# A change to a kernel

A Trainium2 kernel in raw Bass. Each change is traced through the code before it is run; then its result is given, and at the end why.

## The inputs

From the reference program:

~~~python
D_MODEL = 1024
BATCH = 1
SEQ = 256
DEPTH = 1
N_HEADS_A = 8
N_KV_HEADS_A = 2
HEAD_DIM_A = 64
IDX_HEADS = 8
IDX_DIM = 64
TOPK_MAX = 256
Q_BLOCK = 128
CONV_CH = 512
CONV_WIDTH = 31
N_MEM = 256
MEM_HEADS = 4
MEM_HEAD_DIM = 128
N_BRANCHES = 3
N_GROUPS = 4
EXPERTS_PER_GROUP = 8
N_EXPERTS = N_GROUPS * EXPERTS_PER_GROUP
TOP_K_INNER = 2
D_FF_EXPERT = 256
ROPE_THETA = 10000.0
EPS = 1e-6
SPLIT_SIZES = (
    N_HEADS_A * HEAD_DIM_A,
    N_KV_HEADS_A * HEAD_DIM_A,
    N_KV_HEADS_A * HEAD_DIM_A,
    IDX_HEADS * IDX_DIM,
    IDX_DIM,
    IDX_HEADS,
    2 * CONV_CH,
    MEM_HEADS * MEM_HEAD_DIM,
    N_BRANCHES * D_MODEL,
)
IN_COLS = sum(SPLIT_SIZES)
DEPTH_2 = 2
HEAD_DIM = 64
MIX_WIDTH = D_MODEL
ATT_Q_HEADS = (MIX_WIDTH // 2) // HEAD_DIM
ATT_KV_HEADS = 2
ATT_GROUP = ATT_Q_HEADS // ATT_KV_HEADS
ATT_WIDTH = ATT_Q_HEADS * HEAD_DIM
ATT_KV_WIDTH = ATT_KV_HEADS * HEAD_DIM
WINDOW = 128
BLOCK = 128
RWKV_HEADS = (MIX_WIDTH // 4) // HEAD_DIM
N_MOD = 9
def setup_inputs(seed=0):
    out = dict(first_inputs(seed))
    for name, value in second_inputs(seed + 1).items():
        if name != "x":
            out[name + "_2"] = value
    return out
def setup_inputs(seed=0):
    import zlib
    import numpy as np
    out = dict(_drawn_inputs(seed))
    spreads = {}
    factors = {'b_gate': 8.0,
     'ln_b': 4.933,
     'g_mem': 3.443,
     'g_qm': 8.0,
     'g_km': 3.572,
     'b_re': 8.0,
     'att_q_gain_2': 7.604,
     'att_k_gain_2': 7.569,
     'att_sinks_2': 12.271,
     'rwkv_w_w2_2': 8.0,
     'rwkv_a0_2': 3.63,
     'rwkv_a_w2_2': 4.054,
     'rwkv_k_k_2': 2.67,
     'rwkv_gn_w_2': 3.482,
     'rwkv_gn_b_2': 21.868}
    for name, (base, spread) in spreads.items():
        noise = np.random.default_rng([zlib.crc32(name.encode()), seed]).standard_normal(out[name].shape)
        drawn = base * np.exp(spread * noise) if base else spread * noise
        out[name] = __import__('jax').numpy.asarray(drawn.astype(out[name].dtype))
    for name, factor in factors.items():
        out[name] = (out[name] * factor).astype(out[name].dtype)
    return out
~~~

## The kernel

This version passes the check below. Parts that the changes do not touch are left out, as marked.

~~~python
import math
from contextlib import ExitStack
import numpy as np
import concourse.bass as bass
from concourse import mybir
P = 128
D = 1024
KD = D // P
T = 256
NT = T // P
EPS = 1e-6
NEG = -1e30
# ... lines 13 to 20 left out
TAPS = 31
LAYERS = 2
D_FF = 2816
CHUNK = 64
SLOTS = 6
# ... lines 26 to 31 left out
def _constants():
    eye = np.eye(P, dtype=np.float32)
    ones = np.ones((P, P), np.float32)
    p = np.arange(P)
    half = (p[:, None] // 64 == p[None, :] // 64).astype(np.float32)
    rot = np.zeros((P, P), np.float32)
    for m in range(P):
        if m % 64 < 32:
            rot[m + 32, m] = -1.0
        else:
            rot[m - 32, m] = 1.0
    dup0 = (p[:, None] == p[None, :] % 64).astype(np.float32)
    dup1 = (p[:, None] == 64 + p[None, :] % 64).astype(np.float32)
    inv = np.float32(10000.0) ** (-np.arange(32, dtype=np.float32) / np.float32(32))
    ang = np.arange(T, dtype=np.float32)[None, :] * inv[p % 32][:, None].astype(np.float32)
    cos, sin = np.cos(ang).astype(np.float32), np.sin(ang).astype(np.float32)
# ... lines 48 to 57 left out
        blk = p[:, None] // (2 * m) == p[None, :] // (2 * m)
        levels.append((blk & (p[:, None] % (2 * m) < m) & (p[None, :] % (2 * m) >= m)).astype(np.float32))
    reset = np.tile((np.arange(T) % CHUNK != 0).astype(np.float32), (P, 1))
    small = np.zeros((P, 8), np.float32)
# ... lines 62 to 68 stand in the diff
    for name, v in parts.items():
        where[name] = (at, v.shape[1])
        at += v.shape[1]
    return np.ascontiguousarray(np.concatenate(list(parts.values()), axis=1)), where
ROWS_1 = [("g_mix", 8), ("g_mem", 8), ("g_ffn", 8), ("b_gate", 24), ("conv_b", 4), ("ln_g", 4),
          ("ln_b", 4), ("g_qa", 1), ("g_ka", 1), ("g_idx_k", 1), ("g_qm", 1), ("g_km", 1), ("c_2", 8)]
ROWS_2 = [("g_ffn1_2", 8), ("g_mix_2", 8), ("g_ffn2_2", 8), ("att_q_gain_2", 1), ("att_k_gain_2", 1),
# ... lines 76 to 82 stand in the diff
    "read_by_act": "ScalarE has read one and written what came of it",
    "read_by_dve": "VectorE has read one and written what came of it",
# ... lines 85 to 91 stand in the diff
    "att_pT": "transposed probabilities", "oa_ready": "sparse attention output", "om_ready": "memory attention output",
    "swa_ready": "window attention output", "ob_ready": "conv branch output", "router_exp": "the router's exponentials",
    "silu_ready": "silu of a gate block", "praw_ready": "RWKV projections", "lora_in": "low-rank inputs",
    "sw_ready": "decay and rate sigmoids", "kk_sq": "squares of the removal key", "att_sq": "squares of q and k",
    "w_ready": "decay products", "sconv_in": "short conv inputs", "m1_ready": "first half of a doubling",
    "r_ready": "a chunk's right-hand side", "yc_sq": "squares of the centred output",
    "kdup_ready": "keys on both partition halves",
    **{f"hi{x}_ready": "the high part of slab x of a unit" for x in range(3)},
    "h_high": "the high part of a chunk of the normalised residual",
    **{f"lo{x}_ready": "the low part of slab x of a unit, and so the slab is free" for x in range(3)},
    "h_split": "both parts of a chunk of the normalised residual",
    "dve_step": "a step of its own chains", "hn": "a chunk of the normalised residual",
    "memh": "a chunk of the normalised memory", "memh_all": "all of it, its source is free",
    "rs_used": "the reciprocal norms are used", "ki_normed": "index key, normed", "idx_roped": "index queries and key",
    "qka_normed": "queries and key, normed", "rl_used": "rectified logits are used", "qa_roped": "queries, rotated",
    "ka_roped": "key, rotated", "dsa_mask": "the mask of selected keys", "qkm_normed": "memory queries and keys, normed",
    "conv_y": "convolution output", "att_max": "scaled scores and their maxima", "att_p": "probabilities",
    "yc_ready": "centred output", "yn_ready": "scaled output", "merged": "gated sum of the branches",
    "x_ready": "a chunk of the residual", "x_ready_pe": "the last residual", "router_max": "the groups' maximum",
    "router_top2": "the two best experts' logits", "comb_ready": "combine weights",
# ... lines 112 to 125 left out
        self.n, self.i, self.per, self.at = {}, None, {}, {}
# ... lines 127 to 132 left out
        self.i, self.per, self.at = i, per, dict(self.n)
# ... lines 134 to 140 left out
def build(nc, a, out, dbg=None):
# ... lines 142 to 145 left out
    _, CW = _constants()
    n_const = sum(w for _, w in CW.values())
    ctx = ExitStack()
    with ctx:
        def sb(name, shape):
            return ctx.enter_context(nc.sbuf_tensor(name, shape, F))
        S = {name: ctx.enter_context(nc.semaphore(name)) for name in SEMAPHORES}
        const = sb("const", [P, n_const])
        slab = [sb(f"slab{i}", [P, SLAB]) for i in range(SLOTS)]
        par1 = sb("par1", [P, sum(n for _, n in ROWS_1)])
        par2 = sb("par2", [P, LAYERS * sum(n for _, n in ROWS_2)])
        taps = sb("taps", [P, TAPS * 4])
        b_ada = sb("b_ada", [P, LAYERS * 72])
        ada = sb("ada", [P, LAYERS * 72])
        brow = sb("brow", [1, 52])
        bbc = sb("bbc", [P, 52])
        router = sb("router", [P, KD, 36])
        lora_wa = sb("lora_wa", [P, LAYERS, T])
        lora_g = sb("lora_g", [P, LAYERS, T])
        c_act = sb("c_act", [P, KD])
        modg = sb("modg", [P, LAYERS * 6, KD])
        xT = sb("xT", [P, KD, T])
# ... lines 168 to 178 stand in the diff
        region_n = 25700
        region_at = (nc.sbuf_base + 31) // 32 * 32
        region = sb("region", [P, region_n])
        bank = [ctx.enter_context(nc.psum_tensor(f"bank{i}", [P, 512], F)) for i in range(8)]
        def C(name, lo=0, hi=None):
            at, w = CW[name]
            return const[:, at + lo:at + (w if hi is None else hi)]
# ... lines 186 to 198 left out
        B1 = layout(0, qi=(4, T), ki=(T,), wi=(NT, 8), ka=(T,), kdup=(2, T), va=(NT, P), qa=(4, T),
                    u=(4, 30 + T), ug=(4, T), y=(4, T), qm=(4, T), km=(4, T), vm=(NT, 512),
                    memh=(8, T), gate=(24, T), oa=(4, T), score=(NT, T), pick=(NT, T), amask=(NT, T),
                    sc=(2, 512), pr=(2, 512), pT=(2, 512), tmp=(512,), tmp2=(512,))
        B1["om"], B1["ob"], B1["merged"] = B1["qi"], B1["ug"], B1["memh"]
        B1["rl"] = B1["sc"].rearrange("p a (b c) -> p a b c", b=2)
        xin = B1["gate"][:, 0:8, :].rearrange("p a b -> p (a b)").rearrange("p (t d) -> p t d", t=NT)
        memin = B1["gate"][:, 8:16, :].rearrange("p a b -> p (a b)").rearrange("p (t d) -> p t d", t=NT)
# ... lines 207 to 233 left out
        for n, name in enumerate(("sc", "pr", "pT")):
            B2[name] = region[:, decays + n * 1024:decays + (n + 1) * 1024].rearrange("p (a b) -> p a b", a=2)
        B2["th"], B2["yr"] = B2["R"], B2["cs"]
        def par_at(name, layer=None):
            spec, tile = (ROWS_1, par1) if layer is None else (ROWS_2, par2)
            at = 0 if layer is None else layer * sum(n for _, n in ROWS_2)
            for nm, n in spec:
                if nm == name:
                    return tile, at, n
                at += n
            raise KeyError(name)
        def col(name, j=0, layer=None):
            tile, at, _ = par_at(name, layer)
            return tile[:, at + j:at + j + 1]
        ROUTE = {}
        for nm, n in (("gpad", 16), ("epad", 48), ("list1", 8), ("list2", 8), ("lg", 36), ("g8", 8), ("e8", 8),
                      ("ngmax", 1), ("nv1", 1), ("gsum", 1), ("e21", 1), ("d", 1), ("w1", 1), ("w2", 1),
                      ("goh", 4), ("gneg", 4), ("ge", 4)):
            ROUTE[nm] = sum(k for _, k in ROUTE.values()), n
        rscratch = sb("rscratch", [P, NT, sum(k for _, k in ROUTE.values())])
# ... lines 254 to 264 stand in the diff
                    src = a[name][l]
                    if len(src.shape) == 2:
# ... lines 267 to 275 stand in the diff
            yield brow[0:1, 0:4], a["b_rg"]
            yield brow[0:1, 4:36], a["b_re"]
            yield brow[0:1, 36:52], a["att_sinks_2"].rearrange("(o l) h -> o (l h)", o=1)
            yield router[:, :, 0:4], a["w_rg"][0].rearrange("(k p) c -> p k c", p=P)
            yield router[:, :, 4:36], a["w_re"][0].rearrange("(k p) c -> p k c", p=P)
# ... lines 281 to 289 stand in the diff
        ring = []
        for_act, for_dve = [], []
        glu_starts = []
        block = ctx.enter_context(nc.Block())
        GROUPS = [(t, h) for t in range(NT) for h in (0, 1, 4, 5)]
        MEM_GROUPS = [(t, h) for t in range(NT) for h in (0, 2)]
# ... lines 296 to 300 left out
        @block.tensor
        def _(pe):
# ... lines 303 to 305 left out
            def mm(o, lhsT, rhs, start=False):
                return nc.tensor.matmul(o, lhsT, rhs, start=start, stop=True, skip_group_check=True)
            def product(consumer):
                n = len(ring)
                if n >= RING:
                    who, k = ring[n - RING]
                    pe.wait_ge(S["read_by_" + who], k)
                b = n % RING
                ring.append((consumer, sum(r == consumer for r, _ in ring) + 1))
                (for_act if consumer == "act" else for_dve).append(b)
                return bank[b]
# ... lines 317 to 329 left out
            def transpose(o, in_, last=None):
                k = in_.shape[0]
                return nc.tensor.transpose(o, in_, C("eye")[0:k, 0:k])
            def project(rhs, nblocks, consumer, kc=KD, k=16, first=None, per_slab=None):
                block = projection(rhs, nblocks, consumer, kc, k, first, per_slab)
                for b in range(nblocks):
                    block(b)
            def projection(rhs, nblocks, consumer, kc=KD, k=16, first=None, per_slab=None):
                per = per_slab or SLAB // (kc * P)
                here = {}
                def block(b):
# ... lines 341 to 352 left out
            def norm_sum(kc=KD):
                ps = product("act")
                for j in range(kc):
                    if j % 4 == 0:
                        pe.wait_ge(S["sq"], w("sq"))
                    m = mm(ps[:, 0:T], C("ones"), sq[:, j, :], j == 0)
                m.then_inc(S["for_act"], 1)
            def pair_sum(src, mat="half", consumer="act"):
                ps = product(consumer)
                n = src.shape[-1] if len(src.shape) == 2 else 2 * T
                mm(ps[:, 0:n], C(mat), src, True).then_inc(S["for_" + consumer], 1)
            def attention(groups, q, kdup, v, pr, pT, mem=False):
# ... lines 365 to 377 left out
                def turn(g):
# ... lines 379 to 384 left out
                    m.then_inc(S["for_act"], 1)
                def output(g):
# ... lines 387 to 400 left out
                    m.then_inc(S["for_act"], 1)
# ... lines 402 to 414 left out
            def glu_unit(u, moe):
                if moe:
                    pe.wait_ge(S["sel"], w("sel"))
                    mm(bank[2][:, 0:T], C("ones")[0:N_EXP, :], sel[0:N_EXP, u, :], True).then_inc(S["comb_done"], 1)
# ... lines 419 to 442 left out
            def glu(turns, tail, moe):
# ... lines 444 to 452 left out
                with pe.Fori(0, turns) as i:
# ... lines 454 to 457 left out
                    if moe:
                        pe.wait_ge(S["ada_done"], w("ada_done"))
                        for b in range(9):
                            m = mm(bank[3][:, b:b + 1], ada_acc[:, b * P:(b + 1) * P], C("ones")[:, 0:1], b == 0)
# ... lines 462 to 470 left out
                    glu_unit(u, moe)
                for n in range(at, n_slab[0]):
                    w(f"slab{n % SLOTS}_in", 16 if (n - at) % 3 == 2 else 32)
# ... lines 474 to 480 stand in the diff
                    for x in range(4):
# ... lines 482 to 495 stand in the diff
            for kc in range(KD):
                m = mm(ps[:, 0:T], s[:, kc, 0:P], hT[:, kc, :], kc == 0)
            m.then_inc(S["for_act"], 1)
            ps = product("act")
# ... lines 500 to 503 left out
            m.then_inc(S["for_act"], 1)
            used("for_act")
            def key_value():
                s = arrive().rearrange("p (k c) -> p k c", k=KD)
                ps = product("act")
                for kc in range(KD):
                    m = mm(ps[:, 0:T], s[:, kc, 0:P], hT[:, kc, :], kc == 0)
                m.then_inc(S["for_act"], 1)
                ps = product("act")
                for t in range(NT):
                    for kc in range(KD):
                        m = mm(ps[:, t * P:(t + 1) * P], hT[:, kc, t * P:(t + 1) * P], s[:, kc, P:2 * P],
                               t == 0 and kc == 0)
                m.then_inc(S["for_act"], 1)
# ... lines 518 to 523 stand in the diff
                pair_sum(B1["qi"][:, 2 * x:2 * x + 2, :], "rot", "dve")
            pe.wait_ge(S["ki_normed"], w("ki_normed"))
            pair_sum(B1["ki"], "rot", "dve")
            pe.wait_ge(S["qka_sq"], w("qka_sq"))
            pair_sum(sq[:, 1:3, :])
            pair_sum(sq[:, 3:5, :])
            pair_sum(sq[:, 5, :])
            pe.wait_ge(S["idx_roped"], w("idx_roped"))
            for t, h in GROUPS:
                r, wd = (h % 2) * 64, P * (t + 1)
                ps = product("act")
                for j in range(2):
                    m = mm(ps[:, j * wd:(j + 1) * wd], B1["qi"][r:r + 64, h // 2 + j, t * P:(t + 1) * P],
                           B1["ki"][r:r + 64, 0:wd], j == 0)
                m.then_inc(S["for_act"], 1)
            pe.wait_ge(S["qka_normed"], w("qka_normed"))
            for x in range(2):
                pair_sum(B1["qa"][:, 2 * x:2 * x + 2, :], "rot", "dve")
            pair_sum(B1["ka"], "rot", "dve")
# ... lines 543 to 551 left out
            for t in range(NT):
# ... lines 553 to 557 left out
                m.then_inc(S["for_act"], 1)
# ... lines 559 to 577 left out
            own = attention(GROUPS, B1["qa"], B1["kdup"], B1["va"], B1["pr"], B1["pT"])
            mem = attention(MEM_GROUPS, B1["qm"], B1["km"], B1["vm"], B1["pr"], B1["pT"], mem=True)
# ... lines 580 to 601 left out
            for i in range(KD):
                pe.wait_ge(S["hn"], w("hn"))
# ... lines 604 to 616 left out
            for l in range(LAYERS):
                for part in range(2):
# ... lines 619 to 632 left out
                    m.then_inc(S["for_act"], 1)
# ... lines 634 to 637 left out
                    m.then_inc(S["for_act"], 1)
# ... lines 639 to 642 left out
                    m.then_inc(S["for_act"], 1)
# ... lines 644 to 655 left out
                    for src in (V["pm"][:, 4:6, :], V["be"], V["kap"]):
# ... lines 657 to 660 left out
                        m.then_inc(S["for_act"], 1)
# ... lines 662 to 674 left out
                    for lev in range(6):
                        for g in range(2):
# ... lines 677 to 681 left out
                            m.then_inc(S["for_act"], 1)
# ... lines 683 to 704 left out
                    for c4 in range(T // CHUNK):
# ... lines 706 to 717 left out
                        m.then_inc(S["for_act"], 1)
# ... lines 719 to 759 left out
                    parts = [V["o"][:, j, :] for j in range(4)] + [V["yr"][:, j, :] for j in range(2)] \
# ... lines 761 to 786 left out
            for t in range(NT):
                for x in range(2):
# ... lines 789 to 792 left out
                    m.then_inc(S["for_act"], 1)
        @block.scalar
        def _(act):
# ... lines 796 to 800 left out
            def tables(name):
                if table[0] != name:
                    nc.scalar.preload_act_table_set(name)
                    table[0] = name
            LNEXP, SIG, SILU = "natural_log_exp_and_others", "sigmoid_and_others", "silu_and_others"
            def take():
                act.wait_ge(S["for_act"], w("for_act"))
                return bank[next(banks)]
            def read(ins):
                ins.then_inc(S["read_by_act"], 1)
                w("read_by_act")
            def link(ins):
                ins.then_inc(S["act_step"], 1)
                act.wait_ge(S["act_step"], w("act_step"))
            def evac(dst, src_cols=None, func=ACT.Copy, shape=None, **kw):
                ps = take()
                src = ps[:, 0:src_cols or T]
                if shape:
                    src = src.rearrange("p (a b) -> p a b", a=shape)
                read(nc.scalar.activation(dst, src, func, **kw))
            def rsqrt_of(ps_ap, dst, scale, bias, sem=None):
                n = ps_ap.shape[-1]
                if "rs" in w.n:
                    act.wait_ge(S["rs"], w.n["rs"])
                w("rs")
                ins = nc.scalar.activation(lnt[:, 0:n], ps_ap, ACT.Ln, scale=scale, bias=bias)
                read(ins)
                act.wait_ge(S["read_by_act"], w.n["read_by_act"])
                if "rs" in started:
                    act.wait_ge(S["rs_used"], w("rs_used"))
                started.add("rs")
                nc.scalar.activation(dst, lnt[:, 0:n], ACT.Exp, scale=-0.5).then_inc(S[sem], 1)
            def squares(src, dst=None):
                n = src.shape[1]
                for x in range(0, n, 4):
                    nc.scalar.activation(sq[:, x:x + 4, :], src[:, x:x + 4, :], ACT.Square)\
                        .then_inc(S["sq"], 1)
            def norm(src, own=False, scale=1.0 / D, glu_next=False):
                if not own:
                    for i in range(KD):
                        act.wait_ge(S["x_ready"], w("x_ready"))
                squares(src)
                at = split_first() if glu_next else None
                tables(LNEXP)
                rsqrt_of(take()[:, 0:T], rsB[:, 0:T], scale, C("small", 0, 1), "rs")
                if glu_next:
                    split_h()
                else:
                    w("hn", KD)
                return at
            def attention(groups, sc, pr, pT, o, mem=False, sink=None):
# ... lines 852 to 866 left out
                def turned(g):
# ... lines 868 to 870 left out
                    act.wait_ge(S["read_by_act"], w.n["read_by_act"])
                    act.sem_inc(S["att_pT"], 1)
                def output(g):
                    t, h = groups[g]
                    ps = take()
                    if mem:
                        dst = o[:, h:h + 2, t * P:(t + 1) * P]
                        src = ps[:, 0:2 * P]
                    else:
                        r = (h % 2) * 64
                        dst = o[r:r + 64, h // 2:h // 2 + 2, t * P:(t + 1) * P]
# ... lines 882 to 884 left out
            def attend(groups, sc, pr, pT, o, sem, **kw):
# ... lines 886 to 892 left out
                act.wait_ge(S["read_by_act"], w.n["read_by_act"])
                act.sem_inc(S[sem], 1)
            def split_high(x, slot, k):
                act.wait_ge(S[f"slab{slot}_in"], w(f"slab{slot}_in", k))
                nc.scalar.activation(w_hi[x][:, :], slab[slot][:, :], ACT.Copy).then_inc(S[f"hi{x}_ready"], 1)
# ... lines 898 to 904 left out
            def split_h():
                for j in range(KD):
                    act.wait_ge(S["hn"], w("hn"))
                    nc.scalar.activation(h_hi[:, j, :], hT[:, j, :], ACT.Copy).then_inc(S["h_high"], 1)
            def glu(at, turns, tail, moe):
# ... lines 910 to 938 left out
                half = turns // LAYERS
# ... lines 940 to 942 left out
                for l in range(LAYERS):
                    start = 1 if l == 0 else 0
                    k = half - 1 - start
                    with act.Fori(start, half - 1) as i:
                        w.enter(i - start if start else i, per)
                        unit(0, at + 3, True, (l, i, 1, i * 16 + 16 * half * l))
                        unit(1, at + 6, True, (l, i + 1, 0, i * 16 + 16 * half * l + 8))
                        w.leave(k)
# ... lines 951 to 977 stand in the diff
            read(nc.scalar.activation(B1["wi"], ps[:, 0:16].rearrange("p (a b) -> p a b", a=2), ACT.Copy,
                                      scale=8 ** -0.5))
            act.wait_ge(S["read_by_act"], w.n["read_by_act"])
            nc.scalar.activation(sq[:, 0, :], B1["ki"], ACT.Square).then_inc(S["ki_sq"], 1)
            evac(B1["ka"])
# ... lines 983 to 989 stand in the diff
            for x in range(3):
                n = 512 if x < 2 else T
                rsqrt_of(take()[:, 0:n], rsB[:, 0:n], 1.0 / 64, C("small", 0, 1), "rs")
            for g, (t, h) in enumerate(GROUPS):
                wd = P * (t + 1)
                ps = take()
                if g >= 2:
                    act.wait_ge(S["rl_used"], w("rl_used"))
                read(nc.scalar.activation(B1["rl"][:, g % 2, :, 0:wd],
                                          ps[:, 0:2 * wd].rearrange("p (a b) -> p a b", a=2), ACT.Relu,
                                          scale=64 ** -0.5))
                act.wait_ge(S["read_by_act"], w.n["read_by_act"])
                act.sem_inc(S["rl_ready"], 1)
            for c in range(4):
                evac(B1["u"][:, c, 30:30 + T])
            tables(SIG)
            for c in range(4):
                evac(B1["ug"][:, c, :], func=ACT.Sigmoid)
            act.wait_ge(S["read_by_act"], w.n["read_by_act"])
# ... lines 1009 to 1011 left out
            for c in range(4):
                evac(B1["qm"][:, c, :])
            tables(LNEXP)
            for c in range(4):
                evac(B1["km"][:, c, :])
            act.wait_ge(S["read_by_act"], w.n["read_by_act"])
            nc.scalar.activation(sq[:, 0:4, :], B1["qm"], ACT.Square)
            nc.scalar.activation(sq[:, 4:8, :], B1["km"], ACT.Square).then_inc(S["qkm_sq"], 1)
            for t in range(NT):
                evac(B1["vm"][:, t, :], 512)
            for x in range(4):
                rsqrt_of(take()[:, 0:512], rsB[:, 0:512], 1.0 / P, C("small", 0, 1), "rs")
            tables(SIG)
            act.wait_ge(S["memh_all"], w("memh_all"))
            for c in range(24 - GATES_LAST):
                evac(B1["gate"][:, c, :], func=ACT.Sigmoid, bias=col("b_gate", c))
            act.wait_ge(S["yc_ready"], w("yc_ready"))
            squares(B1["y"])
            for c in range(24 - GATES_LAST, 24):
                evac(B1["gate"][:, c, :], func=ACT.Sigmoid, bias=col("b_gate", c))
# ... lines 1032 to 1037 stand in the diff
            m.then_inc(S["ob_ready"], 1)
            tables(LNEXP)
            own = attention(GROUPS, B1["sc"], B1["pr"], B1["pT"], B1["oa"])
            mem = attention(MEM_GROUPS, B1["sc"], B1["pr"], B1["pT"], B1["om"], mem=True)
            both = [(own, g) for g in range(len(GROUPS))] + [(mem, g) for g in range(len(MEM_GROUPS))]
            for i in range(len(both) + 1):
                if i < len(both):
                    (exps, _, _), g = both[i]
                    exps(g)
                if i:
                    (_, turned, output), g = both[i - 1]
                    turned(g)
                    output(g)
                if i == len(GROUPS) or i == len(both):
                    act.wait_ge(S["read_by_act"], w.n["read_by_act"])
                    act.sem_inc(S["oa_ready" if i == len(GROUPS) else "om_ready"], 1)
            at = norm(xT, glu_next=True)
# ... lines 1055 to 1065 left out
            for l in range(LAYERS):
# ... lines 1067 to 1072 left out
                act.wait_ge(S["read_by_act"], w.n["read_by_act"])
# ... lines 1074 to 1090 left out
                act.wait_ge(S["read_by_act"], w.n["read_by_act"])
# ... lines 1092 to 1094 left out
                nc.scalar.activation(sq[:, 0:2, :], V["kk"], ACT.Square).then_inc(S["kk_sq"], 1)
                nc.scalar.activation(sq[:, 2:6, :], V["q"], ACT.Square)
                nc.scalar.activation(sq[:, 6, :], V["k"], ACT.Square).then_inc(S["att_sq"], 1)
                tables(LNEXP)
                act.wait_ge(S["kk_sum"], w("kk_sum"))
                act.wait_ge(S["rs"], w.n["rs"])
# ... lines 1101 to 1103 left out
                nc.scalar.activation(rsB[:, :], lnt[:, :], ACT.Exp, scale=-0.5, bias=C("small", 2, 3))\
                    .then_inc(S["rs"], 1)
# ... lines 1106 to 1119 left out
                act.wait_ge(S["read_by_act"], w.n["read_by_act"])
                act.sem_inc(S["kdup_ready"], 1)
                exps, turned, output = attention(GROUPS, V["sc"], V["pr"], V["pT"], V["o"], sink=l)
                for lev in range(6):
                    for g in range(2):
                        evac(V["M1"][:, g, :], 512)
                        act.wait_ge(S["read_by_act"], w.n["read_by_act"])
                        act.sem_inc(S["m1_ready"], 1)
                    if SHORT_FIRST + lev < 6:
                        evac(short[SHORT_FIRST + lev])
                        if SHORT_FIRST + lev == 5:
                            act.wait_ge(S["read_by_act"], w.n["read_by_act"])
# ... lines 1132 to 1137 left out
                for c4 in range(4):
                    evac(V["R"], T)
                    act.wait_ge(S["read_by_act"], w.n["read_by_act"])
# ... lines 1141 to 1147 left out
                act.wait_ge(S["read_by_act"], w.n["read_by_act"])
                act.sem_inc(S["swa_ready"], 1)
                act.wait_ge(S["yc_ready"], w("yc_ready"))
                nc.scalar.activation(sq[:, 0:2, :], V["W"], ACT.Square).then_inc(S["yc_sq"], 1)
# ... lines 1152 to 1157 left out
            act.wait_ge(S["read_by_act"], w.n["read_by_act"])
# ... lines 1159 to 1163 left out
        def _(dve):
# ... lines 1165 to 1168 left out
            def take():
                dve.wait_ge(S["for_dve"], w("for_dve"))
                return bank[next(banks)]
            def read(ins):
                ins.then_inc(S["read_by_dve"], 1)
                dve.wait_ge(S["read_by_dve"], w("read_by_dve"))
            def step(ins):
# ... lines 1176 to 1179 left out
            def link(ins):
                step(ins)
                later()
            def norm(src, gain, dst, sem="hn", bias=None, last_free=None, n=KD, own=False):
                dve.wait_ge(S["rs"], w("rs"))
                for j in range(n):
                    ins = V_.scalar_tensor_tensor(dst[:, j, :], src[:, j, :], gain(j), rsB[:, 0:T],
                                                  ALU.mult, ALU.mult)
                    if bias is None:
                        ins.then_inc(S[sem], 1)
                    else:
                        step(ins)
                if bias is None:
                    dve.wait_ge(S[sem], w(sem, n))
                    dve.sem_inc(S["rs_used"], 1)
                else:
                    for j in range(n):
                        later(n - 1 - j)
                        V_.tensor_scalar(dst[:, j, :], dst[:, j, :], bias(j), None, ALU.add)\
                            .then_inc(S[sem], 1)
                    dve.wait_ge(S[sem], w(sem, n))
                    dve.sem_inc(S["rs_used"], 1)
# ... lines 1202 to 1210 left out
            def scale_rs(dst, gain_col, nb):
                dve.wait_ge(S["rs"], w("rs"))
# ... lines 1213 to 1215 left out
            def rope(x, nb, tmp, tmp2):
                ps = take()
                cos, sin = C("cos"), C("sin")
                tv, t2 = tmp[:, 0:nb * T], tmp2[:, 0:nb * T]
                src = ps[:, 0:nb * T]
                if nb > 1:
                    cos, sin = b3(cos, nb), b3(sin, nb)
# ... lines 1223 to 1226 left out
            def attention(groups, sc, pr, scale, mask, mem=False, sink=None):
                width = [P * (t + 1) for t in range(NT)] if not mem else [T, T]
                nm, rsum, es, rr = tiny[:, 0:4], tiny[:, 4:8], tiny[:, 8:12], tiny[:, 12:16]
                def scaled(g):
# ... lines 1231 to 1234 left out
                    dst = sc[:, b, 0:2 * wd].rearrange("p (a b) -> p a b", a=2)
# ... lines 1236 to 1267 left out
            def glu(at, turns, tail, moe, gate):
                mine = (0,) if moe else (0, 1)
                A1, A2 = 4, 5
                def ada_ops(k0, k1, u):
                    for kc in range(k0, k1):
# ... lines 1273 to 1276 left out
                        else:
                            ins = V_.scalar_tensor_tensor(acc, ada_in[u][:, kc, :], c_act[:, kc:kc + 1], acc,
# ... lines 1279 to 1286 left out
                def unit(i, u, pos, more):
                    for j in range(2):
# ... lines 1289 to 1298 left out
                        V_.tensor_copy(gu_hi[:, j, :], gu[:, j, :]).then_inc(S["gut"], 1)
# ... lines 1300 to 1335 left out
                for d in range(KD):
                    ps = bank[4 + d // 2][:, (d % 2) * T:(d % 2 + 1) * T]
                    if gate is None:
                        ins = V_.tensor_tensor(xT[:, d, :], xT[:, d, :], ps, ALU.add)
                    else:
                        ins = V_.scalar_tensor_tensor(xT[:, d, :], ps, gate(d), xT[:, d, :], ALU.mult, ALU.add)
                    ins.then_inc(S["x_ready"], 1)
                dve.wait_ge(S["x_ready"], w("x_ready", KD))
            def zero_operand():
# ... lines 1345 to 1355 stand in the diff
                rope(B1["qi"][:, 2 * x:2 * x + 2, :], 2, B1["tmp"], B1["tmp2"])
            rope(B1["ki"], 1, B1["tmp"], B1["tmp2"])
            dve.sem_inc(S["idx_roped"], 1)
            for x in range(2):
# ... lines 1360 to 1362 left out
            for g, (t, h) in enumerate(GROUPS):
                wd = P * (t + 1)
                dve.wait_ge(S["rl_ready"], w("rl_ready"))
                for j in range(2):
                    wcol = B1["wi"][:, t, h + 2 * j:h + 2 * j + 1]
                    src, dst = B1["rl"][:, g % 2, j, 0:wd], B1["score"][:, t, 0:wd]
                    if h == 0 and j == 0:
                        link(V_.tensor_scalar(dst, src, wcol, None, ALU.mult))
                    else:
                        link(V_.scalar_tensor_tensor(dst, src, wcol, dst, ALU.mult, ALU.add))
# ... lines 1373 to 1378 left out
            for t in range(NT):
                wd = P * (t + 1)
                pick = B1["pick"][:, t, 0:wd]
                link(V_.tensor_tensor(pick, B1["score"][:, t, 0:wd], C(f"causal{t}"), ALU.add))
                for r in range(TOPK // 8):
                    link(V_.max(tiny[:, 16:24], pick))
                    link(V_.match_replace(pick, tiny[:, 16:24], pick, PAD))
                link(V_.tensor_scalar(pick, pick, PAD, 1.0, ALU.is_equal, ALU.subtract))
# ... lines 1387 to 1392 stand in the diff
                if k == TAPS_FIRST:
                    later()
                    for x in range(4):
                        nm = "qm" if x < 2 else "km"
                        scale_rs(B1[nm][:, 2 * (x % 2):2 * (x % 2) + 2, :], col("g_qm" if x < 2 else "g_km"), 2)
                    dve.sem_inc(S["qkm_normed"], 1)
                for c in range(4):
                    src, tap = B1["u"][:, c, k:k + T], taps[:, k * 4 + c:k * 4 + c + 1]
                    if k == 0:
                        step(V_.tensor_scalar(B1["y"][:, c, :], src, tap, col("conv_b", c), ALU.mult, ALU.add))
                    else:
                        later(3)
                        step(V_.scalar_tensor_tensor(B1["y"][:, c, :], src, tap, B1["y"][:, c, :],
# ... lines 1406 to 1408 left out
            ps = take()
            for c in range(4):
                ins = V_.scalar_tensor_tensor(B1["y"][:, c, :], ps[:, 0:T], -1.0 / 512, B1["y"][:, c, :],
# ... lines 1412 to 1417 left out
            dve.wait_ge(S["rs"], w("rs"))
# ... lines 1419 to 1433 left out
            own = attention(GROUPS, B1["sc"], B1["pr"], 64 ** -0.5, lambda t: B1["amask"][:, t, 0:P * (t + 1)])
            mem = attention(MEM_GROUPS, B1["sc"], B1["pr"], P ** -0.5, None, mem=True)
# ... lines 1436 to 1464 left out
            for t in range(NT):
# ... lines 1466 to 1469 left out
                ins = V_.tensor_tensor(route("lg", t, 36), ps[:, t * 64:t * 64 + 36], bbc[:, 0:36], ALU.add)
# ... lines 1471 to 1510 left out
            dve.wait_ge(S["c_act"], w("c_act"))
# ... lines 1512 to 1514 left out
            _, _, n2 = par_at("g_ffn1_2", 0)
            for l in range(LAYERS):
                at = 72 * l
                for s, name in enumerate(("g_ffn1_2", "g_mix_2", "g_ffn2_2")):
                    tile, ga, _ = par_at(name, l)
# ... lines 1520 to 1524 left out
            for l in range(LAYERS):
# ... lines 1526 to 1574 left out
                dve.wait_ge(S["rs"], w("rs"))
# ... lines 1576 to 1590 left out
                for x in range(3):
                    dst = V["q"][:, 2 * x:2 * x + 2, :] if x < 2 else V["k"]
# ... lines 1593 to 1603 left out
                                step(V_.tensor_copy(V[o][:, g, :].rearrange("p (a b) -> p a b", a=4), b3(C("eye"), 4)))
# ... lines 1605 to 1664 left out
                dve.wait_ge(S["rs"], w("rs"))
# ... lines 1666 to 1687 left out
        def _(sp):
            w = Seen()
            n_slab = [0]
            def before(n):
                if n >= SLOTS:
                    name, k = slab_end[n - SLOTS]
                    sp.wait_ge(S[name], k)
            def load(src, view=None, first=True):
# ... lines 1696 to 1698 left out
                dst = slab[n % SLOTS]
                sp.dma_start(view(dst) if view else dst[:, :], src).then_inc(S[f"slab{n % SLOTS}_in"], 16)
# ... lines 1701 to 1708 left out
            def glu_loads(w_up, w_down, f0, half, slot, waits):
                for x in range(3):
                    s = (slot + x) % SLOTS
                    if waits:
                        sp.wait_ge(S[waits[x][0]], waits[x][1])
                    if x < 2:
                        for ab in range(2):
                            src = w_up(ab * half, f0 + x * P)
                            dst = slab[s][:, :].rearrange("p (k c) -> p k c", k=KD)[:, :, ab * P:(ab + 1) * P]
                            sp.dma_start(dst, src).then_inc(S[f"slab{s}_in"], 16)
                    else:
                        sp.dma_start(slab[s][:, :].rearrange("p (j d) -> p j d", j=2), w_down(f0))\
                            .then_inc(S[f"slab{s}_in"], 16)
            def glu(turns, tail, up, down, half):
                n0 = n_slab[0]
                for u in range(2):
                    n = n0 + 3 * u
                    glu_loads(lambda ab, f, u=u: up(0, u, ab, f), lambda f, u=u: down(0, u, f), 0, half, n,
                              [slab_end[n + x - SLOTS] for x in range(3)])
                with sp.Fori(1, turns) as i:
                    for u in range(2):
# ... lines 1730 to 1732 left out
                        glu_loads(lambda ab, f, u=u: up(i, u, ab, f), lambda f, u=u: down(i, u, f), 0, half, n, waits)
                n_slab[0] += 6 * turns
                for u in range(tail):
                    n = n_slab[0]
# ... lines 1737 to 1752 stand in the diff
            matrix(a["w_mem_kv"][0], 0, 1024)
            matrix(w_in, 2888, 3072)
            for name in ("w_br_b", "w_br_a", "w_br_m"):
                matrix(a[name][0], 0, D, kc=4)
            matrix(a["w_o"][0], 0, D)
            def moe_up(i, u, ab, f):
                wv = a["w_up"][0].rearrange("e r c -> (e r) c")
                return wv[bass.ds(i * 2 * D + u * D, D), ab + f:ab + f + P].rearrange("(k p) c -> p k c", p=P)
# ... lines 1761 to 1764 left out
            for l in range(LAYERS):
# ... lines 1766 to 1775 left out
                matrix(wm, 0, 768)
                matrix(wm, 1792, 768)
                matrix(a["w_mix_out_2"][l], 0, D)
                ffn(a["w_ffn2_in_2"][l], a["w_ffn2_out_2"][l])
# ... lines 1780 to 1785 stand in the diff
                    .then_inc(S[f"lo{x}_ready"], 1)
            def glu(at, turns, moe):
                mine = (1, 2) if moe else (2,)
                for x in mine:
# ... lines 1790 to 1802 left out
            for n, (at, _) in enumerate(glu_starts):
                glu(at, N_EXP // 2 if n == 0 else 5, n == 0)
ROW_COUNTS = [sum(n for _, n in ROWS_1), LAYERS * sum(n for _, n in ROWS_2), TAPS * 4, 72, 72]
# ... lines 1806 to 1812 left out
def kernel(**inputs):
# ... lines 1814 to 1823 left out
    a["const"] = nc.dram_tensor("in_const", v.shape, mybir.dt.float32, kind="ExternalInput").ap()
# ... lines 1825 to 1828 left out
~~~

## The check

Each version is built for the chip and then run in the instruction-level simulator with its race detector on. The run must end, and the outputs must be finite and agree with the reference within bounds. A version can fail by a data race, a semaphore race, a deadlock, NaN or inf, wrong values, a read of memory that it has not written, or a refusal by the build. The simulator fills memory that was never written with NaN and refuses most reads of bytes that still belong to an earlier tile.

## Change 1, to the kernel above

~~~diff
--- before.py
+++ after.py
@@ -62,7 +62,7 @@
     small[:, 0] = EPS
     small[:, 1] = 64e-5
     small[:, 2] = 0.5 * KK_SHIFT * math.log(2.0)
-    parts = dict(eye=eye, ones=ones, half=half, rot=rot, dup0=dup0, dup1=dup1, small=small, cos=cos,
+    parts = dict(eye=eye, ones=ones, small=small, half=half, rot=rot, dup0=dup0, dup1=dup1, cos=cos,
                  sin=sin, causal0=causal0, causal1=causal1, window1=window1, strict=strict, incl=incl,
                  reset=reset, **{f"level{n}": v for n, v in enumerate(levels)})
     at, where = 0, {}
@@ -76,7 +76,8 @@
           ("rwkv_mu_2", 8), ("rwkv_w0_2", 2), ("rwkv_a0_2", 2), ("rwkv_k_k_2", 2), ("rwkv_k_a_2", 2),
           ("rwkv_r_k_2", 2), ("rwkv_gn_w_2", 2), ("rwkv_gn_b_2", 2), ("conv_w_2", 6)]
 SEMAPHORES = {
-    "const_in": "constants", "x_in": "tokens", "mem_in": "memory tokens", "rows_in": "the small inputs",
+    "const_in": "constants", "x_in": "tokens", "mem_in": "memory tokens", "rows_in": "block 1's vectors",
+    "others_in": "the other small inputs", "const_more": "the other constants",
     **{f"slab{s}_in": "a weight slab in this slot" for s in range(SLOTS)},
     "ada_in0": "an even slab of w_ada", "ada_in1": "an odd one", "out_written": "the result is in DRAM",
     "for_act": "a product for ScalarE", "for_dve": "a product for VectorE",
@@ -85,7 +86,7 @@
     "up_done": "gate|up of 128 hidden features", "down_done": "a unit's part of the output",
     "comb_done": "an expert's combine weights on every partition", "ada_sum": "adaLN sums over partitions",
     "y_done": "the recurrence's output is complete",
-    "act_step": "a step of its own chain", "params": "parameter columns", "c_act": "silu(c)",
+    "act_step": "a step of its own chain", "params_more": "parameter columns of block 2, taps and biases", "params": "parameter columns", "c_act": "silu(c)",
     "sq": "four chunks of squares", "rs": "reciprocal norms", "ki_sq": "squares of the index key",
     "qka_sq": "squares of attention queries and key", "qkm_sq": "squares of memory queries and keys",
     "rl_ready": "rectified index logits", "glu_in": "conv value and gate", "att_exp": "exponentials and sums",
@@ -168,11 +169,11 @@
         hT_at = nc.sbuf_base
         hT = sb("hT", [P, KD, T])
         sq = sb("sq", [P, KD, T])
-        rows = sq[:, :, :].rearrange("p a b -> p (a b)")[:, 0:5 * P].rearrange("p (a b) -> p a b", a=5)
         lnt = sb("lnt", [P, 512])
         rsB = sb("rsB", [P, 512])
         silu = sb("silu", [P, 2, T])
         gu = sb("gu", [P, 2, T])
+        rows = [silu[:, 0, 0:P]] + [gu[:, n // 2, (n % 2) * P:(n % 2 + 1) * P] for n in range(4)]
         sel = sb("sel", [P, 2, T])
         combT = sb("combT", [P, T])
         tiny = sb("tiny", [P, 160])
@@ -254,11 +255,13 @@
         def route(name, t, n):
             at = ROUTE[name][0]
             return rscratch[:, t, at:at + n]
-        def row_loads():
+        def first_rows():
             at = 0
             for name, n in ROWS_1:
                 yield from one_row(0, at, n, a[name][0])
                 at += n
+        def other_rows():
+            yield rows[2][0:TAPS * 4, :], a["conv_w"][0, :, 0, :].rearrange("k (c p) -> (k c) p", p=P)
             at = 0
             for l in range(LAYERS):
                 for name, n in ROWS_2:
@@ -267,9 +270,8 @@
                         src = src.rearrange("a b -> (a b)")
                     yield from one_row(1, at, n, src)
                     at += n
-            yield rows[0:TAPS * 4, 2, :], a["conv_w"][0, :, 0, :].rearrange("k (c p) -> (k c) p", p=P)
             for l in range(LAYERS):
-                yield rows[0:72, 3 + l, :], a["b_ada_2"][l].rearrange("(c p) -> c p", p=P)
+                yield rows[3 + l][0:72, :], a["b_ada_2"][l].rearrange("(c p) -> c p", p=P)
                 yield lora_wa[0:64, l, :], a["rwkv_w_w2_2"][l]
                 yield lora_wa[64:128, l, :], a["rwkv_a_w2_2"][l]
                 yield lora_g[:, l, :], a["rwkv_g_w2_2"][l]
@@ -281,9 +283,9 @@
         def one_row(tile, at, n, src):
             if src.shape[0] == 64:
                 for half in range(2):
-                    yield rows[at:at + 1, tile, half * 64:half * 64 + 64], src.rearrange("(o p) -> o p", o=1)
+                    yield rows[tile][at:at + 1, half * 64:half * 64 + 64], src.rearrange("(o p) -> o p", o=1)
             else:
-                yield rows[at:at + n, tile, :], src.rearrange("(c p) -> c p", p=P)
+                yield rows[tile][at:at + n, :], src.rearrange("(c p) -> c p", p=P)
         def b3(ap, n):
             return ap.unsqueeze(1).to_broadcast([ap.shape[0], n, ap.shape[1]])
         slab_end = []
@@ -474,7 +476,7 @@
             zero = lnt[:, :].bitcast(mybir.dt.bfloat16)[:, 0:512]
             ada_acc = M["ada_acc"].rearrange("p a c -> p (a c)")
             pe.wait_ge(S["const_in"], w("const_in", 16))
-            for src, sem in ((xin, "x_in"), (memin, "mem_in")):
+            def to_features(src, sem):
                 pe.wait_ge(S[sem], w(sem, 16))
                 for kc in range(0, KD, 2):
                     ps = product("act")
@@ -482,14 +484,15 @@
                         m = transpose(ps[:, x * P:(x + 1) * P],
                                       src[:, x % 2, (kc + x // 2) * P:(kc + x // 2 + 1) * P])
                     m.then_inc(S["for_act"], 1)
-            pe.wait_ge(S["rows_in"], 16 * sum(1 for _ in row_loads()))
-            for n, r in enumerate(ROW_COUNTS):
+            def to_columns(n):
                 ps = product("act")
-                transpose(ps[:, 0:r], rows[0:r, n, :]).then_inc(S["for_act"], 1)
-            ps = product("act")
-            mm(ps[:, 0:52], C("ones")[0:1, :], brow[0:1, :], True).then_inc(S["for_act"], 1)
+                transpose(ps[:, 0:ROW_COUNTS[n]], rows[n][0:ROW_COUNTS[n], :]).then_inc(S["for_act"], 1)
+            to_features(xin, "x_in")
             norm_sum()
+            pe.wait_ge(S["rows_in"], 16 * sum(1 for _ in first_rows()))
+            to_columns(0)
             project(hT, 4, "act", first="hn")
+            to_features(memin, "mem_in")
             norm_sum()
             s = arrive(48).rearrange("p (k c) -> p k c", k=KD)
             ps = product("act")
@@ -518,6 +521,12 @@
                 used("for_act")
             key_value()
             project(hT, 4, "act")
+            pe.wait_ge(S["others_in"], 16 * sum(1 for _ in other_rows()))
+            for n in range(1, len(ROW_COUNTS)):
+                to_columns(n)
+            ps = product("act")
+            mm(ps[:, 0:52], C("ones")[0:1, :], brow[0:1, :], True).then_inc(S["for_act"], 1)
+            pe.wait_ge(S["const_more"], w("const_more", 16))
             pe.wait_ge(S["ki_sq"], w("ki_sq"))
             pair_sum(sq[:, 0, :])
             for x in range(2):
@@ -951,27 +960,26 @@
                     n = 16 * (half * (l + 1) - 1)
                     unit(0, at + 3, True, (l, half - 1, 1, n))
                     unit(1, at + 6, l < LAYERS - 1, (l + 1, 0, 0, n + 8) if l < LAYERS - 1 else None)
-            for n, (dst, src) in enumerate(row_loads()):
+            for dst, src in first_rows():
                 act.dma_start(dst, src).then_inc(S["rows_in"], 16)
             act.wait_ge(S["const_in"], w("const_in", 16))
+            def columns(dst, n):
+                ps = take()
+                read(nc.scalar.activation(dst[:, 0:n], ps[:, 0:n], ACT.Copy))
             for kc in range(0, KD, 2):
                 evac(xT[:, kc:kc + 2, :].rearrange("p a b -> p (a b)"), 512)
+            squares(xT)
+            tables(LNEXP)
+            rsqrt_of(take()[:, 0:T], rsB[:, 0:T], 1.0 / D, C("small", 0, 1), "rs")
+            columns(par1, ROW_COUNTS[0])
+            act.wait_ge(S["read_by_act"], w.n["read_by_act"])
+            act.sem_inc(S["params"], 1)
+            w("hn", KD)
+            for c in range(4):
+                evac(B1["qi"][:, c, :])
             for kc in range(0, KD, 2):
                 evac(memT[:, kc:kc + 2, :].rearrange("p a b -> p (a b)"), 512)
-            for dst, n in ((par1, ROW_COUNTS[0]), (par2, ROW_COUNTS[1]), (taps, ROW_COUNTS[2]),
-                           (b_ada[:, 0:72], 72), (b_ada[:, 72:144], 72), (bbc, 52)):
-                ps = take()
-                read(nc.scalar.activation(dst[:, 0:n], ps[:, 0:n], ACT.Copy))
-            act.wait_ge(S["read_by_act"], w.n["read_by_act"])
-            act.sem_inc(S["params"], 1)
-            tables(SILU)
-            _, ca, _ = par_at("c_2")
-            link(nc.scalar.activation(c_act[:, :], par1[:, ca:ca + KD], ACT.Silu))
-            act.sem_inc(S["c_act"], 1)
-            norm(xT, own=True)
             squares(memT)
-            for c in range(4):
-                evac(B1["qi"][:, c, :])
             rsqrt_of(take()[:, 0:T], rsB[:, 0:T], 1.0 / D, C("small", 0, 1), "rs")
             evac(B1["ki"])
             ps = take()
@@ -983,7 +991,11 @@
             evac(B1["va"], shape=2)
             for c in range(4):
                 evac(B1["qa"][:, c, :])
+            for dst, n in ((par2, ROW_COUNTS[1]), (taps, ROW_COUNTS[2]),
+                           (b_ada[:, 0:72], 72), (b_ada[:, 72:144], 72), (bbc, 52)):
+                columns(dst, n)
             act.wait_ge(S["read_by_act"], w.n["read_by_act"])
+            act.sem_inc(S["params_more"], 1)
             nc.scalar.activation(sq[:, 1:5, :], B1["qa"], ACT.Square)
             nc.scalar.activation(sq[:, 5, :], B1["ka"], ACT.Square).then_inc(S["qka_sq"], 1)
             rsqrt_of(take()[:, 0:T], rsB[:, 0:T], 1.0 / 64, C("small", 0, 1), "rs")
@@ -1032,6 +1044,8 @@
             tables(LNEXP)
             rsqrt_of(take()[:, 0:T], rsB[:, 0:T], 1.0 / 512, C("small", 0, 1), "rs")
             tables(SILU)
+            _, ca, _ = par_at("c_2")
+            nc.scalar.activation(c_act[:, :], par1[:, ca:ca + KD], ACT.Silu).then_inc(S["c_act"], 1)
             act.wait_ge(S["yn_ready"], w("yn_ready"))
             for c in range(4):
                 m = nc.scalar.activation(B1["ob"][:, c, :], B1["y"][:, c, :], ACT.Silu, bias=col("ln_b", c))
@@ -1345,11 +1359,11 @@
                 link(V_.memset(lnt[:, :], 0.0))
                 dve.sem_inc(S["zero"], 1)
             dve.wait_ge(S["params"], w("params"))
-            dve.wait_ge(S["const_in"], w("const_in", 16))
             link(V_.memset(B1["u"][:, :, 0:30], 0.0))
             norm(xT, lambda j: col("g_mix", j), hT)
             norm(memT, lambda j: col("g_mem", j), B1["memh"], "memh")
             dve.sem_inc(S["memh_all"], 1)
+            dve.wait_ge(S["const_more"], w("const_more", 16))
             scale_rs(B1["ki"], col("g_idx_k"), 1)
             dve.sem_inc(S["ki_normed"], 1)
             for x in range(2):
@@ -1387,6 +1401,7 @@
                 link(V_.scalar_tensor_tensor(B1["amask"][:, t, 0:wd], pick, -NEG, C(f"causal{t}"),
                                              ALU.mult, ALU.add))
             dve.sem_inc(S["dsa_mask"], 1)
+            dve.wait_ge(S["params_more"], w("params_more"))
             dve.wait_ge(S["glu_in"], w("glu_in"))
             link(V_.tensor_tensor(B1["u"][:, :, 30:30 + T], B1["u"][:, :, 30:30 + T], B1["ug"], ALU.mult))
             for k in range(TAPS):
@@ -1737,16 +1752,18 @@
                     glu_loads(lambda ab, f, u=u: up(turns, u, ab, f), lambda f, u=u: down(turns, u, f), 0, half, n,
                               [slab_end[n + x - SLOTS] for x in range(3)])
                     n_slab[0] += 3
-            sp.dma_start(const[:, :], a["const"]).then_inc(S["const_in"], 16)
+            first_c = CW["half"][0]
+            sp.dma_start(const[:, 0:first_c], a["const"][:, 0:first_c]).then_inc(S["const_in"], 16)
             sp.dma_start(xin, a["x"][0].rearrange("(t p) d -> p t d", p=P)).then_inc(S["x_in"], 16)
-            sp.dma_start(memin, a["mem"][0].rearrange("(t p) d -> p t d", p=P)).then_inc(S["mem_in"], 16)
             w_in = a["w_in"][0]
             matrix(w_in, 768, 512)
+            sp.dma_start(memin, a["mem"][0].rearrange("(t p) d -> p t d", p=P)).then_inc(S["mem_in"], 16)
             for x, (c0, cn, d0) in enumerate(((1280, 64, 0), (1280, 64, 64), (1344, 8, 128))):
                 load(w_in[:, c0:c0 + cn].rearrange("(k p) c -> p k c", p=P),
                      lambda d, d0=d0, cn=cn: d[:, :].rearrange("p (k c) -> p k c", k=KD)[:, :, d0:d0 + cn], x == 0)
             done()
             matrix(w_in, 512, 256)
+            sp.dma_start(const[:, first_c:], a["const"][:, first_c:]).then_inc(S["const_more"], 16)
             matrix(w_in, 0, 512)
             matrix(w_in, 1352, 1024)
             matrix(w_in, 2376, 512)
@@ -1780,6 +1797,8 @@
         @block.gpsimd
         def _(pool):
             w = Seen()
+            for dst, src in other_rows():
+                pool.dma_start(dst, src).then_inc(S["others_in"], 16)
             def split_low(x, n):
                 pool.wait_ge(S[f"hi{x}_ready"], w(f"hi{x}_ready"))
                 nc.gpsimd.tensor_tensor(w_lo[x][:, :], slab[n % SLOTS][:, :], w_hi[x][:, :].bitcast(F), ALU.subtract)\
~~~

### Trace

1. The hunks in order.
 - `parts`: `small` moves to third place, so `const` starts eye, ones, small, then half.
 - `SEMAPHORES` gains `others_in`, `const_more` and `params_more`.
 - `rows` becomes five 128-column views: one in `silu`, four in `gu`. It was a view of `sq`.
 - `row_loads` splits into `first_rows` (ACT queue, `rows_in`) and `other_rows` (Pool queue, `others_in`). `one_row` indexes the list.
 - TensorE: `to_features` and `to_columns` are separate, the order is new, and there are late waits on `others_in` and `const_more`.
 - ScalarE: new evacuation order, `columns`, `params` raised early, `params_more` raised late, the c_act Silu moved.
 - VectorE: the `const_in` wait becomes `const_more`, placed later, and a `params_more` wait is added.
 - SP: two `const` DMAs; `memin` comes after the first weight matrix.
 - Pool: issues `other_rows`.

2. Is the constant split consistent? `first_c = CW["half"][0]`, and the dictionary order is eye, ones, small, half. With eye and ones of 128 columns and small of 8, `first_c` is 264. The DMAs write columns 0:264 and 264:end, so they are disjoint. Before `const_more`, TensorE uses `C("eye")` and `C("ones")`, and ScalarE uses `C("small", 0, 1)`; all are in the first part, and both engines wait for `const_in`. The first `half` and `rot` products stand after `pe.wait_ge(S["const_more"], ...)`. VectorE's norms use `rsB` and gains; `rope` and `causal` come after its own `const_more` wait. That closes.

3. Do the row views overlap? `rows[0]` is `silu[:, 0, 0:128]`. For n = 0 to 3, `rows[n+1]` is `gu[:, 0, 0:128]`, `gu[:, 0, 128:256]`, `gu[:, 1, 0:128]`, `gu[:, 1, 128:256]`. All are distinct. TensorE waits for `16 * sum(...)` on each semaphore, the whole count of its generator, before transposing. The first printed later users of `gu` and `silu` are the glu units, much later. Partition starts are unchanged from before. No fault here.

4. Do producer and consumer orders agree for ScalarE products?
 - TensorE: four x transposes, `norm_sum`, column 0, four `qi`, four mem transposes, `norm_sum`, `ki`, `wi`, then `ka`, `va`, four `qa`, columns 1 to 4, and the 52-column brow product.
 - ScalarE: four `xT` evacuations, `rsqrt_of`, `columns(par1)`, four `qi`, four `memT`, `rsqrt_of`, `ki`, `wi`, `ka`, `va`, four `qa`, five `columns` calls with par2, taps, two b_ada, bbc.
 The two lists match one for one, so banks and counts pair. The next TensorE product is `pair_sum(sq[:, 0, :])`, matched by the first post-qka `rsqrt_of`.

5. Can the new order lock up? `project(..., first="hn")` needs VectorE's x norm, which needs `params` and `rs`. ScalarE raises `rs` after `norm_sum` and `params` after column 0, both issued by TensorE before `project`. `memin` waits behind `matrix(w_in, 768, 512)` on SP, whose slots are free at the start. The second `rsqrt_of` waits for `rs_used`, raised at the end of VectorE's first norm. No cycle appears in the printed lines.

6. Which waits went with the reordered ScalarE block? The old text was: evacuate `xT`, evacuate `memT`, copy the columns, then `act.wait_ge(S["read_by_act"], w.n["read_by_act"])`, and only later `norm(xT, own=True)` and `squares(memT)`. That wait covered all evacuations before any square read them. The new text is:
 `evac(xT[:, kc:kc + 2, :]...)` for kc = 0, 2, 4, 6, then at once `squares(xT)`.

7. Does anything inside `evac` or `squares` replace that wait? `evac` calls `read`, which does `ins.then_inc(S["read_by_act"], 1)` and `w("read_by_act")`. On ScalarE the second only advances the expected count; there is no `act.wait_ge`, unlike VectorE's `read`, which does wait. `squares` only issues `nc.scalar.activation(sq[:, x:x + 4, :], src[:, x:x + 4, :], ACT.Square)` with an increment of `sq`.

8. By hand:
 - kc = 0 writes chunks 0 and 1, count 1; kc = 2 chunks 2 and 3, count 2; kc = 4 chunks 4 and 5, count 3; kc = 6 chunks 6 and 7, count 4.
 - Square 0 reads chunks 0 to 3. Square 1 reads chunks 4 to 7.
 Before Square 1 no wait for count 4 exists. The last wait is the `take()` of kc = 6, on `for_act`, which precedes the fourth write and says nothing of its completion. A TensorE ring wait on an earlier evacuation could order some earlier chunks, but never the fourth. So chunks 6 and 7 are written by one ScalarE instruction and read by another with nothing between.

9. Could ScalarE's queue order be enough? The Trainium skill calls the ScalarE queue strict FIFO, which is issue order. Its Vector engine page reports a ScalarE accumulator output read stale by the next op as `scale` without a semaphore, and says the vendor compiler treats a same-engine read-after-write as needing one. The kernel itself guards each such pair: in `rsqrt_of` a `read_by_act` wait stands between Ln and Exp on `lnt`, and the same wait precedes the Square of `B1["ki"]`. The suspicion holds: an unordered pair on `xT`.

10. The same at `squares(memT)`: the four `memT` evacuations stand directly before it, and no `read_by_act` wait follows them. The kc = 6 write of `memT` and the second Square are unordered too.

11. Remaining places.
 - `squares(memT)` overwrites `sq` after TensorE's first `norm_sum` read it; the first `rsqrt_of(take()...)` waited for that product. Ordered.
 - VectorE's x norm reads `xT` after `rs`, and `rsqrt_of` has waited for the whole `read_by_act` count by then. Ordered.
 - The moved c_act Silu reads `par1`, whose copy was waited for before `params`. It raises `c_act` itself on completion, which replaces the `link`.
 - `taps` are first read after `params_more`; `bbc` and `b_ada` come later still.
 - The `qka` squares follow the retained `read_by_act` wait.

12. Weighing. The orders, counts, constants and row buffers all hold. The one fault is that the reordering moved `squares(xT)` and `squares(memT)` ahead of any wait for ScalarE's own writes. It lies on every schedule near the kernel's start, and a race detector that needs completion order should report it first. Stale values would be the consequence, met later. The forecast is a data race on `xT`.

Verdict before the run: it fails with a data race (chance of passing: 6 in 100).

### Result

The version failed with a data race.

~~~text
RaceCondition: Single-core race (core 0)
READ(xT) without proper synchronization with prior op WRITE(xT) which is Activation instruction #17, but this READ is only synchronized with Activation instructions through #0.
Prior Instruction I-5140 : ACT Activation wait:S[for_act]>=1 out=[dt.float32@xT_set:[[2048, 128], [1, 512]]] in=[dt.float32@bank0_set:[[512, 128], [1, 512]], 0, 1, 0] func=ActivationFunctionType.Copy  update:S[read_by_act]++1
Current Instruction I-5147 : ACT Activation out=[dt.float32@sq_set:[[2048, 128], [1, 1024]]] in=[dt.float32@xT_set:[[2048, 128], [1, 1024]], 0, 1, 0] func=ActivationFunctionType.Square  update:S[sq]++1
~~~

## Trying a fix

Steps 6 to 8 found this: the message pairs I-5140, the first `xT` evacuation from bank0, with I-5147, the Square of chunks 0 to 3, so the earliest pair is reported. Step 10 names the same slip at `squares(memT)`. Both need a completed `read_by_act` count.

~~~diff
--- before.py
+++ after.py
@@ -969,4 +969,5 @@
             for kc in range(0, KD, 2):
                 evac(xT[:, kc:kc + 2, :].rearrange("p a b -> p (a b)"), 512)
+            act.wait_ge(S["read_by_act"], w.n["read_by_act"])
             squares(xT)
             tables(LNEXP)
@@ -980,4 +981,5 @@
             for kc in range(0, KD, 2):
                 evac(memT[:, kc:kc + 2, :].rearrange("p a b -> p (a b)"), 512)
+            act.wait_ge(S["read_by_act"], w.n["read_by_act"])
             squares(memT)
             rsqrt_of(take()[:, 0:T], rsB[:, 0:T], 1.0 / D, C("small", 0, 1), "rs")
~~~

Each wait asks for every evacuation issued so far, so all chunks of `xT` and `memT` are written before a Square reads them. The awaited increments come from earlier ScalarE instructions whose products need no later ScalarE work, and no count changes, so a new deadlock is unlikely. The remaining risk is a second fault hidden by the first, chiefly a reader in left-out lines of a constant or small input that now arrives late. Chance of passing: 82 in 100.

The patched version passed the check.

The pass confirms that completion waits on ScalarE's own evacuations close the race; the patched version was not run on a chip. The patch cures the fault and keeps the change. The first Square of each tensor reads only chunks 0 to 3, yet it now waits for chunks 4 to 7 too. The wait before `squares(memT)` was not tested alone, since the message names `xT`.

## Why change 1 failed

The rule comes from the message: a ScalarE read must be synchronised with the ScalarE write before it, and in-order issue on ScalarE is not counted. Before the change, the `read_by_act` wait after the copies of the parameter columns stood ahead of both norms and protected both tensors.

Harm on a chip is unclear. The Trainium skill's Vector engine page measured stale same-engine reads, but found that one intervening VectorE op removed them. Here three evacuations stand between the reported write and read; the page's one ScalarE case is an accumulator output used as the next op's `scale`, and no run shows this pair on a chip.

The trace in hindsight. Steps 6 to 8 decided it. Step 8 was narrower than the result: it pinned the kc = 6 write against the second Square and left earlier chunks to a possible ring wait. The message reports the kc = 0 write against the first Square. `RING` is not printed, so that doubt could not be closed on paper.

Step 12's "Stale values would be the consequence" was not shown by any run; one Square also stands between the kc = 6 write and the second Square. Its "ahead of any wait for ScalarE's own writes" is too wide for `squares(memT)`: the waits in the first `rsqrt_of` and before `params` stand ahead of that call, but neither counts the `memT` evacuations. Step 10's pair on `memT` was not reported by itself, and the patched version waits there too. The pass agrees with steps 2 to 5 as far as the simulator checks them.

To carry over. When a write or an operation that reads its result is moved, even if both run on one engine, find the completion wait that ordered them and check that one still does. In this kernel ScalarE's `read` only increments the semaphore and advances the expected count, while VectorE's also waits.
